# Mixer output projection split into an NSA half and a retention half, with the NSA normalisation applied after the projection; scaling and PSUM tags in the selected/window attention heads changed

A Trainium2 kernel in Tile, reviewed for correctness before it was run.

## The reference

~~~python
import jax, jax.numpy as jnp
from jax import lax
import numpy as np
D_MODEL = 1024
BATCH = 1
SEQ = 512
DEPTH = 2
NSA_HEADS = 8
NSA_HEAD_DIM = 64
NSA_KV_HEADS = 2
NSA_GROUP = NSA_HEADS // NSA_KV_HEADS
NSA_WIDTH = NSA_HEADS * NSA_HEAD_DIM
KV_WIDTH = NSA_KV_HEADS * NSA_HEAD_DIM
CMP_LEN = 32
CMP_STRIDE = 16
CMP_HIDDEN = 256
SLC_LEN = 64
SLC_TOPN = 16
WINDOW = 512
Q_BLOCK = 128
RET_HEADS = 4
RET_HEAD_DIM = 128
RET_WIDTH = RET_HEADS * RET_HEAD_DIM
RET_CHUNK = 128
MEM_LEN = 256
MEM_HEADS = 4
MEM_HEAD_DIM = D_MODEL // MEM_HEADS
D_FF = 2816
EPS = 1e-6
NEG = -1e30
IN_SIZES = (NSA_WIDTH,
            KV_WIDTH, KV_WIDTH,
            KV_WIDTH, KV_WIDTH,
            KV_WIDTH, KV_WIDTH,
            NSA_HEADS * 3,
            RET_WIDTH, RET_WIDTH, RET_WIDTH, RET_WIDTH)
IN_WIDTH = sum(IN_SIZES)
IN_OFFSETS = tuple(int(o) for o in np.cumsum(IN_SIZES)[:-1])
kernel_name = "hymba_nsa_retention_macaron"
def rms_norm(x, g):
    xf = x.astype(jnp.float32)
    y = xf * lax.rsqrt(jnp.mean(xf * xf, axis=-1, keepdims=True) + EPS)
    return (y * g.astype(jnp.float32)).astype(x.dtype)
def swiglu(x, w_gate, w_up, w_down):
    return (jax.nn.silu(x @ w_gate) * (x @ w_up)) @ w_down
def masked_softmax(s, mask):
    s = jnp.where(mask, s, NEG)
    m = jnp.max(s, axis=-1, keepdims=True)
    p = jnp.where(mask, jnp.exp(s - m), 0.0)
    return p / jnp.maximum(jnp.sum(p, axis=-1, keepdims=True), 1e-30)
def alibi_slopes(n):
    return jnp.asarray(2.0 ** (-8.0 * np.arange(1, n + 1) / n), dtype=jnp.float32)
def compress(kv, pe, w1, w2):
    B, T, G, dh = kv.shape
    nc = (T - CMP_LEN) // CMP_STRIDE + 1
    idx = np.arange(nc)[:, None] * CMP_STRIDE + np.arange(CMP_LEN)[None, :]
    blocks = kv[:, idx] + pe[None, None, :, None, :]
    flat = blocks.transpose(0, 1, 3, 2, 4).reshape(B, nc, G, CMP_LEN * dh)
    return jax.nn.silu(flat @ w1) @ w2
def nsa_mixer(q, k_cmp, v_cmp, k_slc, v_slc, k_win, v_win, gates, cmp_pe, cmp_w1, cmp_w2):
    B, T = q.shape[:2]
    G, R, dh = NSA_KV_HEADS, NSA_GROUP, NSA_HEAD_DIM
    scale = dh ** -0.5
    slopes = alibi_slopes(NSA_HEADS).reshape(G, R)
    kc = compress(k_cmp, cmp_pe[0], cmp_w1[0], cmp_w2[0])
    vc = compress(v_cmp, cmp_pe[1], cmp_w1[1], cmp_w2[1])
    nc = kc.shape[1]
    nsel = T // SLC_LEN
    n_top = min(SLC_TOPN, nsel)
    c_start_np = np.arange(nc) * CMP_STRIDE
    c_end_np = c_start_np + CMP_LEN - 1
    s_start_np = np.arange(nsel) * SLC_LEN
    s_end_np = s_start_np + SLC_LEN - 1
    overlap = jnp.asarray(np.clip(np.minimum(c_end_np[:, None], s_end_np[None, :])
                                  - np.maximum(c_start_np[:, None], s_start_np[None, :]) + 1,
                                  0, None) / CMP_LEN, dtype=jnp.float32)
    c_end = jnp.asarray(c_end_np, dtype=jnp.int32)
    c_mid = jnp.asarray(c_start_np + (CMP_LEN - 1) / 2.0, dtype=jnp.float32)
    k_blocks = k_slc.reshape(B, nsel, SLC_LEN, G, dh).transpose(0, 3, 1, 2, 4)
    v_blocks = v_slc.reshape(B, nsel, SLC_LEN, G, dh).transpose(0, 3, 1, 2, 4)
    k_win_p = jnp.pad(k_win, ((0, 0), (WINDOW, 0), (0, 0), (0, 0)))
    v_win_p = jnp.pad(v_win, ((0, 0), (WINDOW, 0), (0, 0), (0, 0)))
    nb = T // Q_BLOCK
    qb = q.reshape(B, nb, Q_BLOCK, G, R, dh).transpose(1, 0, 2, 3, 4, 5)
    gb = gates.reshape(B, nb, Q_BLOCK, G, R, 3).transpose(1, 0, 2, 3, 4, 5)
    b_ix = jnp.arange(B)[:, None, None, None]
    g_ix = jnp.arange(G)[None, None, :, None]
    jb = jnp.arange(nsel)
    def block_fn(args):
        i, qi, gi = args
        t = i * Q_BLOCK + jnp.arange(Q_BLOCK)
        tf = t.astype(jnp.float32)
        s_c = jnp.einsum('bqgrd,bngd->bgrqn', qi, kc).astype(jnp.float32) * scale
        s_c = s_c - slopes[None, :, :, None, None] * (tf[:, None] - c_mid[None, :])
        p_c = masked_softmax(s_c, (c_end[None, :] <= t[:, None])[None, None, None])
        o_c = jnp.einsum('bgrqn,bngd->bqgrd', p_c.astype(vc.dtype), vc)
        imp = jnp.einsum('bgrqn,nj->bqgj', p_c, overlap)
        cur = t // SLC_LEN
        forced = (jb[None, :] == 0) | (jb[None, :] == cur[:, None]) | (jb[None, :] == cur[:, None] - 1)
        valid = jb[None, :] <= cur[:, None]
        imp = jnp.where(forced[None, :, None, :], 1e4,
                        jnp.where(valid[None, :, None, :], imp, -1.0))
        _, idx = lax.top_k(imp, n_top)
        ks = k_blocks[b_ix, g_ix, idx].reshape(B, Q_BLOCK, G, n_top * SLC_LEN, dh)
        vs = v_blocks[b_ix, g_ix, idx].reshape(B, Q_BLOCK, G, n_top * SLC_LEN, dh)
        spos = (idx[..., None] * SLC_LEN + jnp.arange(SLC_LEN)).reshape(B, Q_BLOCK, G, 1, n_top * SLC_LEN)
        dist_s = t[None, :, None, None, None] - spos
        s_s = jnp.einsum('bqgrd,bqgmd->bqgrm', qi, ks).astype(jnp.float32) * scale
        s_s = s_s - slopes[None, None, :, :, None] * dist_s.astype(jnp.float32)
        p_s = masked_softmax(s_s, dist_s >= 0)
        o_s = jnp.einsum('bqgrm,bqgmd->bqgrd', p_s.astype(vs.dtype), vs)
        kw = lax.dynamic_slice_in_dim(k_win_p, i * Q_BLOCK, WINDOW + Q_BLOCK, axis=1)
        vw = lax.dynamic_slice_in_dim(v_win_p, i * Q_BLOCK, WINDOW + Q_BLOCK, axis=1)
        kpos = i * Q_BLOCK - WINDOW + jnp.arange(WINDOW + Q_BLOCK)
        dist_w = t[:, None] - kpos[None, :]
        mask_w = (dist_w >= 0) & (dist_w < WINDOW) & (kpos[None, :] >= 0)
        s_w = jnp.einsum('bqgrd,bkgd->bqgrk', qi, kw).astype(jnp.float32) * scale
        s_w = s_w - slopes[None, None, :, :, None] * dist_w[None, :, None, None, :].astype(jnp.float32)
        p_w = masked_softmax(s_w, mask_w[None, :, None, None, :])
        o_w = jnp.einsum('bqgrk,bkgd->bqgrd', p_w.astype(vw.dtype), vw)
        gs = jax.nn.sigmoid(gi.astype(jnp.float32))
        o = (gs[..., 0:1] * o_c.astype(jnp.float32) + gs[..., 1:2] * o_s.astype(jnp.float32)
             + gs[..., 2:3] * o_w.astype(jnp.float32))
        return o.reshape(B, Q_BLOCK, NSA_WIDTH).astype(q.dtype)
    out = lax.map(block_fn, (jnp.arange(nb), qb, gb))
    return out.transpose(1, 0, 2, 3).reshape(B, T, NSA_WIDTH)
def retention(q, k, v, g, gn_gain):
    B, T, Hr, d = q.shape
    C = RET_CHUNK
    nch = T // C
    log_g = jnp.log(1.0 - jnp.exp2(-5.0 - jnp.arange(Hr, dtype=jnp.float32)))
    pos = jnp.arange(C, dtype=jnp.float32)
    diff = pos[:, None] - pos[None, :]
    decay_mask = jnp.where(diff >= 0, jnp.exp(jnp.maximum(diff, 0.0) * log_g[:, None, None]), 0.0)
    q_dec = jnp.exp((pos + 1.0) * log_g[:, None])
    k_dec = jnp.exp((C - 1.0 - pos) * log_g[:, None])
    chunk_dec = jnp.exp(C * log_g)
    def to_chunks(a):
        return a.astype(jnp.float32).reshape(B, nch, C, Hr, d).transpose(1, 0, 3, 2, 4)
    qc, kc, vc = to_chunks(q), to_chunks(k * (d ** -0.5)), to_chunks(v)
    def step(state, xs):
        qi, ki, vi = xs
        s = jnp.einsum('bhnd,bhmd->bhnm', qi, ki) * decay_mask[None]
        inner = jnp.einsum('bhnm,bhmd->bhnd', s, vi)
        cross = jnp.einsum('bhnd,bhde->bhne', qi, state) * q_dec[None, :, :, None]
        new_state = (state * chunk_dec[None, :, None, None]
                     + jnp.einsum('bhmd,bhme->bhde', ki * k_dec[None, :, :, None], vi))
        return new_state, inner + cross
    state0 = jnp.zeros((B, Hr, d, d), jnp.float32)
    _, o = lax.scan(step, state0, (qc, kc, vc))
    o = o.transpose(1, 0, 3, 2, 4).reshape(B, T, Hr, d)
    mu = jnp.mean(o, axis=-1, keepdims=True)
    var = jnp.mean(jnp.square(o - mu), axis=-1, keepdims=True)
    o = (o - mu) * lax.rsqrt(var + EPS) * gn_gain.astype(jnp.float32).reshape(Hr, d)
    o = o.reshape(B, T, RET_WIDTH) * jax.nn.silu(g.astype(jnp.float32))
    return o.astype(q.dtype)
def hybrid_mixer(h, w_in, cmp_pe, cmp_w1, cmp_w2, nsa_out_g, ret_gn_g, w_out):
    B, T, _ = h.shape
    parts = jnp.split(h @ w_in, IN_OFFSETS, axis=-1)
    q_n, kc, vc, ks, vs, kw, vw, gates, q_r, k_r, v_r, g_r = parts
    kvs = lambda a: a.reshape(B, T, NSA_KV_HEADS, NSA_HEAD_DIM)
    o_nsa = nsa_mixer(q_n.reshape(B, T, NSA_HEADS, NSA_HEAD_DIM), kvs(kc), kvs(vc), kvs(ks), kvs(vs),
                      kvs(kw), kvs(vw), gates.reshape(B, T, NSA_HEADS, 3), cmp_pe, cmp_w1, cmp_w2)
    o_nsa = rms_norm(o_nsa, nsa_out_g)
    rs = lambda a: a.reshape(B, T, RET_HEADS, RET_HEAD_DIM)
    o_ret = retention(rs(q_r), rs(k_r), rs(v_r), g_r, ret_gn_g)
    return jnp.concatenate([o_nsa, o_ret], axis=-1) @ w_out
def memory_xattn(h, m, wq, wk, wv, wo):
    B, T, _ = h.shape
    M = m.shape[1]
    q = (h @ wq).reshape(B, T, MEM_HEADS, MEM_HEAD_DIM)
    k = (m @ wk).reshape(B, M, MEM_HEADS, MEM_HEAD_DIM)
    v = (m @ wv).reshape(B, M, MEM_HEADS, MEM_HEAD_DIM)
    s = jnp.einsum('bthd,bmhd->bhtm', q, k).astype(jnp.float32) * (MEM_HEAD_DIM ** -0.5)
    p = jax.nn.softmax(s, axis=-1)
    o = jnp.einsum('bhtm,bmhd->bthd', p.astype(v.dtype), v).reshape(B, T, D_MODEL)
    return o @ wo
def setup_inputs(seed: int = 0) -> dict:
    key = jax.random.key(seed)
    ks = jax.random.split(key, 28)
    f32 = jnp.float32
    def dense(k, shape, fan_in):
        return jax.random.normal(k, shape, f32) * (fan_in ** -0.5)
    def gain(k, n):
        return 1.0 + 0.02 * jax.random.normal(k, (DEPTH, n), f32)
    L, dh = CMP_LEN, NSA_HEAD_DIM
    return {
        "x": jax.random.normal(ks[0], (BATCH, SEQ, D_MODEL), f32),
        "mem": jax.random.normal(ks[1], (BATCH, MEM_LEN, D_MODEL), f32),
        "ffn1_pre_g": gain(ks[2], D_MODEL),
        "ffn1_w_gate": dense(ks[3], (DEPTH, D_MODEL, D_FF), D_MODEL),
        "ffn1_w_up": dense(ks[4], (DEPTH, D_MODEL, D_FF), D_MODEL),
        "ffn1_w_down": dense(ks[5], (DEPTH, D_FF, D_MODEL), D_FF),
        "ffn1_post_g": gain(ks[6], D_MODEL),
        "mix_pre_g": gain(ks[7], D_MODEL),
        "w_in": dense(ks[8], (DEPTH, D_MODEL, IN_WIDTH), D_MODEL),
        "cmp_pe": 0.5 * jax.random.normal(ks[9], (DEPTH, 2, L, dh), f32),
        "cmp_w1": dense(ks[10], (DEPTH, 2, L * dh, CMP_HIDDEN), L * dh),
        "cmp_w2": dense(ks[11], (DEPTH, 2, CMP_HIDDEN, dh), CMP_HIDDEN),
        "nsa_out_g": gain(ks[12], NSA_WIDTH),
        "ret_gn_g": gain(ks[13], RET_WIDTH),
        "w_out": dense(ks[14], (DEPTH, NSA_WIDTH + RET_WIDTH, D_MODEL), NSA_WIDTH + RET_WIDTH),
        "mix_post_g": gain(ks[15], D_MODEL),
        "xa_pre_g": gain(ks[16], D_MODEL),
        "xa_mem_g": gain(ks[17], D_MODEL),
        "xa_wq": dense(ks[18], (DEPTH, D_MODEL, D_MODEL), D_MODEL),
        "xa_wk": dense(ks[19], (DEPTH, D_MODEL, D_MODEL), D_MODEL),
        "xa_wv": dense(ks[20], (DEPTH, D_MODEL, D_MODEL), D_MODEL),
        "xa_wo": dense(ks[21], (DEPTH, D_MODEL, D_MODEL), D_MODEL),
        "xa_post_g": gain(ks[22], D_MODEL),
        "ffn2_pre_g": gain(ks[23], D_MODEL),
        "ffn2_w_gate": dense(ks[24], (DEPTH, D_MODEL, D_FF), D_MODEL),
        "ffn2_w_up": dense(ks[25], (DEPTH, D_MODEL, D_FF), D_MODEL),
        "ffn2_w_down": dense(ks[26], (DEPTH, D_FF, D_MODEL), D_FF),
        "ffn2_post_g": gain(ks[27], D_MODEL),
    }
def reference(x, mem, ffn1_pre_g, ffn1_w_gate, ffn1_w_up, ffn1_w_down, ffn1_post_g,
              mix_pre_g, w_in, cmp_pe, cmp_w1, cmp_w2, nsa_out_g, ret_gn_g, w_out, mix_post_g,
              xa_pre_g, xa_mem_g, xa_wq, xa_wk, xa_wv, xa_wo, xa_post_g,
              ffn2_pre_g, ffn2_w_gate, ffn2_w_up, ffn2_w_down, ffn2_post_g):
    for l in range(DEPTH):
        y = swiglu(rms_norm(x, ffn1_pre_g[l]), ffn1_w_gate[l], ffn1_w_up[l], ffn1_w_down[l])
        x = x + 0.5 * rms_norm(y, ffn1_post_g[l])
        y = hybrid_mixer(rms_norm(x, mix_pre_g[l]), w_in[l], cmp_pe[l], cmp_w1[l], cmp_w2[l],
                         nsa_out_g[l], ret_gn_g[l], w_out[l])
        x = x + rms_norm(y, mix_post_g[l])
        y = memory_xattn(rms_norm(x, xa_pre_g[l]), rms_norm(mem, xa_mem_g[l]),
                         xa_wq[l], xa_wk[l], xa_wv[l], xa_wo[l])
        x = x + rms_norm(y, xa_post_g[l])
        y = swiglu(rms_norm(x, ffn2_pre_g[l]), ffn2_w_gate[l], ffn2_w_up[l], ffn2_w_down[l])
        x = x + 0.5 * rms_norm(y, ffn2_post_g[l])
    return x
_drawn_inputs = setup_inputs
def setup_inputs(seed=0):
    import zlib
    import numpy as np
    out = dict(_drawn_inputs(seed))
    spreads = {}
    factors = {'ffn1_pre_g': 2.748,
     'ffn1_post_g': 3.922,
     'nsa_out_g': 3.402,
     'ret_gn_g': 6.007,
     'mix_post_g': 2.842,
     'xa_pre_g': 3.676,
     'xa_post_g': 3.446,
     'ffn2_pre_g': 5.4,
     'ffn2_post_g': 7.736}
    for name, (base, spread) in spreads.items():
        noise = np.random.default_rng([zlib.crc32(name.encode()), seed]).standard_normal(out[name].shape)
        drawn = base * np.exp(spread * noise) if base else spread * noise
        out[name] = __import__('jax').numpy.asarray(drawn.astype(out[name].dtype))
    for name, factor in factors.items():
        out[name] = (out[name] * factor).astype(out[name].dtype)
    return out
~~~

## The kernel before

This version passed the check below.

Parts that the change does not touch are left out, as marked.

~~~python
from contextlib import ExitStack
import numpy as np
import concourse.bass as bass
import concourse.tile as tile
from concourse import mybir
from concourse._compat import with_exitstack
F32 = mybir.dt.float32
F32R = mybir.dt.float32r
I32 = mybir.dt.int32
AF = mybir.ActivationFunctionType
ALU = mybir.AluOpType
AX = mybir.AxisListType
PSUM = bass.MemoryType.PSUM
P = 128
T = 512
NT = T // P
D = 1024
NC = D // P
DEPTH = 2
FF = 2816
NF = FF // P
GROUPS = ((0, 8), (8, 15), (15, 22))
HALVES = (slice(0, T // 2), slice(T // 2, T))
MEM = 256
EPS = 1e-6
NEG = -1e30
H = 8
DH = 64
NCMP = 31
RH = 4
G_F1PRE, G_F1POST, G_MIXPRE, G_MIXPOST, G_XAPRE, G_XAMEM, G_XAPOST, G_F2PRE, G_F2POST = (8 * i for i in range(9))
G_NSA, G_RET, G_W2, G_PE = 72, 76, 80, 336
NSMALL = 400
C_ID, C_ALIBI, C_VALID, C_QS = 0, 128, 640, 641
NCONST = 645
FF_UNITS = {"ffn1": ("ffn1_gu", "ffn1_dn"), "ffn2": ("ffn2_gu", "ffn2_dn")}
@with_exitstack
def trunk(ctx: ExitStack, tc: tile.TileContext, a: dict, out: bass.AP):
    nc = tc.nc
    pe, act, dve, pool = nc.tensor, nc.scalar, nc.vector, nc.gpsimd
    cp = ctx.enter_context(tc.tile_pool(name="const", bufs=1))
    wp = ctx.enter_context(tc.tile_pool(name="wts", bufs=4))
    bp = ctx.enter_context(tc.tile_pool(name="work", bufs=1))
    sp = ctx.enter_context(tc.tile_pool(name="small", bufs=12))
    pp = ctx.enter_context(tc.tile_pool(name="psum", bufs=1, space=PSUM))
    slots = {"b": 28, "xs": 16, "h": 16, "kv": 6}
    def big(name, dt=F32, shape=(P, T), tag="b"):
        return bp.tile(list(shape), dt, name=name, tag=tag, bufs=slots[tag])
    def acc(name):
        return pp.tile([P, T], F32, name=name, tag="mm", bufs=4)
    def aux(name):
        return pp.tile([P, T], F32, name=name, tag="s", bufs=4)
    def tiny(name, n, dt=F32):
        return sp.tile([P, n], dt, name=name, tag="t%d" % n, bufs=4 if n > 8 else 16)
    ones = cp.tile([P, 64], F32, name="ones")
    dve.memset(ones, 1.0)
    small = [cp.tile([P, NSMALL], F32, name=f"small{l}") for l in range(DEPTH)]
    x = [cp.tile([P, T], F32, name=f"x{c}") for c in range(NC)]
    cst = cp.tile([P, NCONST], F32, name="cst")
# ... lines 60 to 62 left out
    def unit(src, n):
        raw = wp.tile([P, 1024], F32, name="raw", tag="raw", bufs=3)[:, :n]
        nc.sync.dma_start(raw, src)
        hi = wp.tile([P, 1024], F32R, name="whi", tag="whi", bufs=3)[:, :n]
        lo = wp.tile([P, 1024], F32R, name="wlo", tag="wlo", bufs=3)[:, :n]
        act.activation(hi, raw, AF.Copy)
        dve.tensor_tensor(lo, raw, hi.bitcast(F32), op=ALU.subtract)
        return hi, lo
    def raw_unit(src, n):
        raw = wp.tile([P, 1024], F32, name="raw", tag="raw", bufs=3)[:, :n]
        nc.sync.dma_start(raw, src)
        return raw
    nc.sync.dma_start(small[0], a["small"][0])
    nc.sync.dma_start(x[0], a["xT"][0])
    first = {0: unit(a["ffn1_gu"][0, 0, 0], 1024)}
    for c in range(1, 4):
        nc.sync.dma_start(x[c], a["xT"][c])
    first[1] = unit(a["ffn1_gu"][0, 0, 1], 1024)
    for c in range(4, NC):
        nc.sync.dma_start(x[c], a["xT"][c])
# ... lines 83 to 85 left out
    for l in range(DEPTH):
        s = small[l]
        for g, lst in ((G_F1POST, half1), (G_F2POST, half2)):
            hg = cp.tile([P, NC], F32, name=f"hg{l}_{g}")
            dve.tensor_scalar(hg, s[:, g : g + NC], 0.5, None, op0=ALU.mult)
            lst.append(hg)
    def mm3(ps, ah, al, bh, bl, start, stop):
        pe.matmul(ps, ah, bh, start=start, stop=False)
        pe.matmul(ps, ah, bl, start=False, stop=False)
        pe.matmul(ps, al, bh, start=False, stop=stop)
    def split(src, name, gain=None, tag="b"):
        hi = big(name + "h", F32R, tag=tag)
        lo = big(name + "l", F32R, tag=tag)
        if gain is None:
            act.activation(hi, src, AF.Copy)
            dve.tensor_tensor(lo, src, hi.bitcast(F32), op=ALU.subtract)
        else:
            act.activation(hi, src, AF.Copy, scale=gain)
            dve.scalar_tensor_tensor(lo, src, gain, hi.bitcast(F32), op0=ALU.mult, op1=ALU.subtract)
        return hi, lo
    def newton(v, n):
        i1 = tiny("rs_i", n, I32)
        dve.tensor_scalar(i1, v.bitcast(I32), 1, None, op0=ALU.logical_shift_right)
        y = tiny("rs_y", n)
        dve.tensor_scalar(y.bitcast(I32), i1, -1.0, 1597463007.0, op0=ALU.mult, op1=ALU.add)
        for _ in range(3):
            t = tiny("rs_t", n)
# ... lines 113 to 115 left out
            y2 = tiny("rs_y", n)
            dve.scalar_tensor_tensor(y2, t2, 1.5, y, op0=ALU.add, op1=ALU.mult)
            y = y2
        return y
    def sumsq(acc_t, src, c, eng):
        if c == 0:
            n = src.shape[-1]
            acc_t = big("ssq")[:, :n]
            act.activation(acc_t, src, AF.Square)
            return acc_t
        sq = big("sq")[:, : acc_t.shape[-1]]
        act.activation(sq, src, AF.Square)
        eng.tensor_tensor(acc_t, acc_t, sq, op=ALU.add)
        return acc_t
    def rms_cols(ssq, n, width):
        nt = width // P
        ps = aux("rms_ps")
        for j in range(nt):
            pe.matmul(ps[:, j * 64 : (j + 1) * 64], ssq[:, j * P : (j + 1) * P], ones, start=True, stop=True)
        v = tiny("rms_v", nt)
        dve.tensor_scalar(v, ps[:, : nt * 64].rearrange("p (j n) -> p j n", n=64)[:, :, 0], 1.0 / n, EPS, op0=ALU.mult, op1=ALU.add)
        return newton(v, nt)
    def row_bc(cols, nt):
        ps = aux("bc_ps")
        for j in range(nt):
            pe.matmul(ps[:, j * P : (j + 1) * P], cols[:, j : j + 1].to_broadcast([P, P]), ident, start=True, stop=True)
        return ps[:, : nt * P]
    xs = []
    def split_x(c, gcols, ts_=slice(0, T)):
        if len(xs) == c:
            xs.append((big("xsh", F32R, tag="xs"), big("xsl", F32R, tag="xs")))
        hi, lo = xs[c][0][:, ts_], xs[c][1][:, ts_]
        g = gcols[:, c : c + 1]
        act.activation(hi, x[c][:, ts_], AF.Copy, scale=g)
        dve.scalar_tensor_tensor(lo, x[c][:, ts_], g, hi.bitcast(F32), op0=ALU.mult, op1=ALU.subtract)
    def gcols(l, col):
        return small[l][:, col : col + NC]
    def prenorm():
        xh, xl = [h for h, _ in xs], [lo for _, lo in xs]
        xs.clear()
        ssq, part = None, None
        for c in range(4):
            ssq = sumsq(ssq, x[c], c, pool)
        for c in range(4, NC):
            part = sumsq(part, x[c], c - 4, dve)
        dve.tensor_tensor(ssq, ssq, part, op=ALU.add)
        cols = rms_cols(ssq, D, T)
        ps = row_bc(cols, NT)
        bc = big("rstd_bc")
        act.activation(bc, ps, AF.Copy)
        return xh, xl, cols, bc
    def postnorm(y, ssq, gains, nxt, ts_=slice(0, T)):
        w = ts_.stop - ts_.start
        ps = row_bc(rms_cols(ssq[:, ts_], D, w), w // P)
        for c in range(NC):
            t = big("yn")[:, :w]
            dve.scalar_tensor_tensor(t, y[c][:, ts_], gains[:, c : c + 1], ps, op0=ALU.mult, op1=ALU.mult)
            (dve if c == 0 else pool).tensor_tensor(x[c][:, ts_], x[c][:, ts_], t, op=ALU.add)
            split_x(c, nxt, ts_)
    def out_proj(src, l, oh, ol):
        y, ssq = [], None
        for c in range(NC):
            wh, wl = unit(src[l, c], 1024)
            ps = acc("ps_o")
            for k in range(NC):
                s = slice(k * P, (k + 1) * P)
                mm3(ps, wh[:, s], wl[:, s], oh[k], ol[k], k == 0, k == NC - 1)
            ssq = sumsq(ssq, ps, c, dve if c == NC - 1 else pool)
            yc = big("y")
            dve.tensor_copy(yc, ps)
            y.append(yc)
        return y, ssq
    def out_halves(src, l, oh, ol, gains, nxt):
        y, ssq, w = [], None, {}
        for c in range(NC):
            wh, wl = unit(src[l, c], 1024)
            y.append(big("y"))
            if c >= NC - 2:
                w[c] = wh, wl
                continue
            ps = acc("ps_o")
            for k in range(NC):
                s = slice(k * P, (k + 1) * P)
                mm3(ps, wh[:, s], wl[:, s], oh[k], ol[k], k == 0, k == NC - 1)
            ssq = sumsq(ssq, ps, c, pool)
            dve.tensor_copy(y[c], ps)
        for ts_ in HALVES:
            for c in w:
                ps = acc("ps_o")[:, : T // 2]
                for k in range(NC):
                    s = slice(k * P, (k + 1) * P)
                    mm3(ps, w[c][0][:, s], w[c][1][:, s], oh[k][:, ts_], ol[k][:, ts_], k == 0, k == NC - 1)
                sq = big("sq")[:, : T // 2]
                act.activation(sq, ps, AF.Square)
                dve.tensor_tensor(ssq[:, ts_], ssq[:, ts_], sq, op=ALU.add)
                dve.tensor_copy(y[c][:, ts_], ps)
            postnorm(y, ssq, gains, nxt, ts_)
    def ffn(l, which, gains, nxt, filler=None, prep=None, halves=False):
        gu, dn = FF_UNITS[which]
        if filler:
            filler()
        xh, xl, cols, bc = prenorm()
        y, ssq = [None] * NC, None
        for gi, (f0, f1) in enumerate(GROUPS):
            hh, hl = [], []
            for f in range(f0, f1):
                w = [first.pop(b) if b in first else unit(a[gu][l, f, b], 1024) for b in range(2)]
                pss = [acc("ps_gu") for _ in range(2)]
                for ts_ in HALVES if halves and f == 0 else (slice(0, T),):
                    for (wh, wl), ps in zip(w, pss):
                        for k in range(NC):
                            s = slice(k * P, (k + 1) * P)
                            mm3(ps[:, ts_], wh[:, s], wl[:, s], xh[k][:, ts_], xl[k][:, ts_], k == 0, k == NC - 1)
                g1 = big("g1")
                dve.tensor_tensor(g1, pss[0], bc, op=ALU.mult)
                th = big("th")
                act.activation(th, g1, AF.Tanh, scale=0.5)
                u1 = big("u1")
                dve.tensor_tensor(u1, pss[1], bc, op=ALU.mult)
                dve.scalar_tensor_tensor(g1, th, 1.0, g1, op0=ALU.add, op1=ALU.mult)
                dve.scalar_tensor_tensor(u1, g1, 0.5, u1, op0=ALU.mult, op1=ALU.mult)
                h_, l_ = split(u1, "h", tag="h")
                hh.append(h_)
                hl.append(l_)
            n = f1 - f0
            last = gi == len(GROUPS) - 1
# ... lines 242 to 246 left out
            for c in range(NC):
                wh, wl = unit(a[dn][l, c][:, f0 * P : f1 * P], n * P)
                ps = acc("ps_dn")
                for k in range(n):
                    s = slice(k * P, (k + 1) * P)
                    mm3(ps, wh[:, s], wl[:, s], hh[k], hl[k], k == 0, k == n - 1)
                if gi == 0:
                    y[c] = big("y")
                    act.activation(y[c], ps, AF.Copy)
                else:
                    dve.tensor_tensor(y[c], ps, y[c], op=ALU.add)
                if last:
                    ssq = sumsq(ssq, y[c], c, dve if c == NC - 1 else pool)
        postnorm(y, ssq, gains, nxt)
    def down_halves(src, f0, n, hh, hl, y, gains):
        w = []
        for c in range(NC):
            if c < 3:
                wh, wl = unit(src[c][:, f0 * P : (f0 + n) * P], n * P)
                w.append([(wh[:, k * P : (k + 1) * P], wl[:, k * P : (k + 1) * P]) for k in range(n)])
            else:
                raw = raw_unit(src[c][:, f0 * P : (f0 + n) * P], n * P)
                parts = []
                for k0 in (0, 4):
                    m = min(4, n - k0) * P
                    tag = "kv" if c == 3 else "xs"
                    h_, l_ = big("dh", F32R, tag=tag)[:, :m], big("dl", F32R, tag=tag)[:, :m]
                    act.activation(h_, raw[:, k0 * P : k0 * P + m], AF.Copy)
                    dve.tensor_tensor(l_, raw[:, k0 * P : k0 * P + m], h_.bitcast(F32), op=ALU.subtract)
                    parts += [(h_[:, k * P : (k + 1) * P], l_[:, k * P : (k + 1) * P]) for k in range(m // P)]
                w.append(parts)
        for ts_ in HALVES:
            ssq = None
            for c in range(NC):
                ps = acc("ps_dn")[:, : T // 2]
                for k in range(n):
                    mm3(ps, w[c][k][0], w[c][k][1], hh[k][:, ts_], hl[k][:, ts_], k == 0, k == n - 1)
                dve.tensor_tensor(y[c][:, ts_], ps, y[c][:, ts_], op=ALU.add)
                ssq = sumsq(ssq, y[c][:, ts_], c, dve if c == NC - 1 else pool)
            ps = row_bc(rms_cols(ssq, D, T // 2), NT // 2)
            for c in range(NC):
                t = big("yn")[:, : T // 2]
                dve.scalar_tensor_tensor(t, y[c][:, ts_], gains[:, c : c + 1], ps, op0=ALU.mult, op1=ALU.mult)
                (dve if c % 2 == 0 else pool).tensor_tensor(x[c][:, ts_], x[c][:, ts_], t, op=ALU.add)
                nc.sync.dma_start(out[c][:, ts_], x[c][:, ts_])
    mem_rows = {}
    kv = {}
    def mem_norm():
        ssq = None
        for c in range(NC):
            m = bp.tile([P, MEM], F32, name="memc", tag="mc", bufs=3)
            nc.scalar.dma_start(m, a["memT"][c])
            ssq = sumsq(ssq, m, c, pool)
        cols = rms_cols(ssq, D, MEM)
        ps = row_bc(cols, 2)
        bc = cp.tile([P, MEM], F32, name="mem_bc")
        act.activation(bc, ps, AF.Copy)
        keep = cp.tile([P, 2], F32, name="mem_cols")
        dve.tensor_copy(keep, cols)
        mem_rows["bc"], mem_rows["cols"] = bc, keep
    def mem_split(l):
        mh, ml = [], []
        for c in range(NC):
            m = bp.tile([P, MEM], F32, name="memc", tag="mc", bufs=3)
            nc.scalar.dma_start(m, a["memT"][c])
            hl = big("memg", F32R, tag="xs").rearrange("p (s m) -> p s m", s=2)
            g = small[l][:, G_XAMEM + c : G_XAMEM + c + 1]
            act.activation(hl[:, 0], m, AF.Copy, scale=g)
            dve.scalar_tensor_tensor(hl[:, 1], m, g, hl[:, 0].bitcast(F32), op0=ALU.mult, op1=ALU.subtract)
            mh.append(hl[:, 0])
            ml.append(hl[:, 1])
        kv["m", l] = (mh, ml)
    def mem_keys(l, c0, c1):
        mh, ml = kv["m", l]
        for c in range(c0, c1):
            wh, wl = unit(a["wk"][l, c], 1024)
            ps = acc("ps_mk")[:, :MEM]
            for k in range(NC):
                s = slice(k * P, (k + 1) * P)
# ... lines 326 to 328 left out
            dve.tensor_tensor(kv["k", l, c // 2][:, c % 2], ps, mem_rows["bc"], op=ALU.mult)
    def mem_values(l, half):
        mh, ml = kv["m", l]
        ps = [acc("ps_mv") for _ in range(2)]
# ... lines 333 to 344 left out
    def mixer(l, nxt, filler=None, prep=None):
# ... lines 346 to 356 left out
        def fm_plain(j, name, tag="b"):
            t = big(name, tag=tag)
            dve.tensor_tensor(t, fm(j), bc, op=ALU.mult)
            return t
        def tm(src, n, per):
            ps = [acc("ps_tm") for _ in range(NT)]
            for k0 in range(0, NC, per):
# ... lines 364 to 372 left out
        kb = sp.tile([P, 4, 64], F32, name="kb", tag="kb", bufs=1)
# ... lines 374 to 406 left out
        def compressed(v, hid):
            w2 = sm[:, G_W2 + v * P : G_W2 + (v + 1) * P].rearrange("p (c d) -> p c d", c=2)
            if v == 0:
# ... lines 410 to 413 left out
                pool.tensor_copy(w2f.rearrange("p (c u d) -> p c u d", c=2, u=2), w2d)
                pk = aux("ps_kc")[:, :64]
                for hc in range(2):
                    pe.matmul(pk, w2f[:, hc * P : (hc + 1) * P], hid[:, hc].rearrange("p g n -> p (g n)"),
                              start=hc == 0, stop=hc == 1)
                for c in range(4):
                    g = c // 2
                    for u in range(2):
                        r = slice(u * DH, (u + 1) * DH)
                        dve.tensor_scalar(kb[r, c, u * 32 : u * 32 + 32], pk[r, g * 32 : g * 32 + 32],
                                          0.5 * 2.0 ** -(2 * c + u + 1), None, op0=ALU.mult)
            else:
                for g in range(2):
                    h4 = big("h4")[:, :256].rearrange("p (c r n) -> p c r n", c=2, r=4)
                    for r in range(4):
                        pool.tensor_copy(h4[:, :, r], hid[:, :, g])
                    pv = aux("ps_vc")[:, :DH]
                    for hc in range(2):
                        pe.matmul(pv, h4[:, hc].rearrange("p r n -> p (r n)"), w2[:, hc], start=hc == 0, stop=hc == 1)
                    for r in range(4):
                        rs = slice(r * 32, (r + 1) * 32)
                        dve.tensor_scalar(vb[rs, g, r * DH : (r + 1) * DH], pv[rs], 0.5, None, op0=ALU.mult)
        cf = [blocks(v, fm_plain(6 + v, "kvc")) for v in range(2)]
        q = []
        ph = [aux("ps_hid")[:, :64] for _ in range(2)]
        for c in range(4):
            t = big("q")
            dve.scalar_tensor_tensor(t, fm(c), cst[:, C_QS + c : C_QS + c + 1], bc, op0=ALU.mult, op1=ALU.mult)
            q.append(t)
            compress(0, cf[0], ph, c, c + 1)
        hid_k = hidden(ph)
        ph = [aux("ps_hid")[:, :64] for _ in range(2)]
        ksel = []
        for b in range(2):
            ksel.append(fm_plain(4 + b, "ksel"))
            compress(1, cf[1], ph, 2 * b, 2 * b + 2)
            if b == 0:
# ... lines 451 to 453 left out
        gates = sp.tile([P, NT, 24], F32, name="gates", tag="gates", bufs=2)
        for i, ps in enumerate(tm(a["win_vg"][l], 280, 3)):
            t = big("vsel", F32R, shape=(P, 4, 2, DH))
            pv4 = ps[:, :256].rearrange("p (u d) -> p u d", u=4)
            act.activation(t[:, :, 0], pv4, AF.Copy, scale=cols[:, i : i + 1])
            dve.scalar_tensor_tensor(t[:, :, 1], pv4, cols[:, i : i + 1], t[:, :, 0].bitcast(F32), op0=ALU.mult, op1=ALU.subtract)
            vsel.append(t)
            act.activation(gates[:, i], ps[:, 256:280], AF.Copy, scale=cols[:, i : i + 1])
        compressed(1, hid_v)
        act.activation(gates, gates, AF.Tanh, scale=0.5)
        dve.tensor_scalar(gates, gates, 0.5, 0.5, op0=ALU.mult, op1=ALU.add)
        g0 = gates[:, 0].rearrange("p (h b) -> p h b", b=3)[:, :, 0]
        dve.tensor_scalar(g0, g0, valid, None, op0=ALU.mult)
        o_nsa = [bp.tile([P, T], F32, name="onsa", tag="onsa", bufs=4) for _ in range(4)]
# ... lines 468 to 472 left out
        def cmp_attn(i):
            ps = aux("ps_cs")[:, :256]
            for c in range(4):
                pe.matmul(ps[:, c * 64 : (c + 1) * 64], q[c][:, i * P : (i + 1) * P], kb[:, c], start=True, stop=True)
            pc = big("cp")[:, :256]
            s = pc.rearrange("p (h n) -> p h n", h=H)
            dve.tensor_tensor(s, ps.rearrange("p (h n) -> p h n", h=H), tcm[i], op=ALU.add)
            m = tiny("cmx", H)
            dve.tensor_reduce(m, s, axis=AX.X, op=ALU.max)
            dve.tensor_tensor(s, s, m.unsqueeze(2).to_broadcast([P, H, 32]), op=ALU.subtract)
            act.activation(pc, pc, AF.Exp)
            sm_ = tiny("csm", H)
            dve.tensor_reduce(sm_, s, axis=AX.X, op=ALU.add)
            r = tiny("crc", H)
            dve.reciprocal(r, sm_)
# ... lines 488 to 491 left out
        def cmp_out(pcs):
            for g in range(2):
                pt = aux("ps_ct")
                for i in range(NT):
                    pe.transpose(pt[:, i * P : (i + 1) * P], pcs[i][:, g * P : (g + 1) * P], ident)
                pT = big("cpT")
                act.activation(pT, pt, AF.Copy)
                for c in range(2):
                    po = aux("ps_co")
                    pe.matmul(po, vb[:, g, c * P : (c + 1) * P], pT, start=True, stop=True)
                    act.activation(o_nsa[2 * g + c], po, AF.Copy)
        kst = {}
        def stack_keys(g):
            rows = slice(g * DH, (g + 1) * DH)
            other = slice((1 - g) * DH, (2 - g) * DH)
            for b in range(2):
                kh, kl = big("ksth", F32R), big("kstl", F32R)
                act.activation(kh[rows], ksel[b][rows], AF.Copy)
                act.activation(kh[other], ksel[b][rows], AF.Copy)
                dve.tensor_tensor(kl[rows], ksel[b][rows], kh[rows].bitcast(F32), op=ALU.subtract)
                dve.tensor_tensor(kl[other], ksel[b][rows], kh[rows].bitcast(F32), op=ALU.subtract)
                kst[b, g] = (kh, kl)
        def head_query(h):
            odd = h % 2
            own = slice(odd * DH, (odd + 1) * DH)
            oth = slice((1 - odd) * DH, (2 - odd) * DH)
            q2 = big("q2", F32R)
            src = q[h // 2][own]
            act.activation(q2[own], src, AF.Copy)
            dve.tensor_tensor(q2[oth], src, q2[own].bitcast(F32), op=ALU.subtract)
            return q2
        def head_scores(h, b, q2):
            sums = tiny("ssum", NT)
            kh, kl = kst[b, h // 4]
            pr = [None] * NT
            pr[3] = big("p")
            t = big("p")
            pr[2], pr[0] = t[:, :384], t[:, 384:]
            pr[1] = big("p")[:, :256]
            lo = None
            for i in (3, 2, 1, 0):
                n = (i + 1) * P
                nn = max(n, 256)
                if i > 1:
                    ps = aux("ps_s")
                else:
                    lo = aux("ps_s") if i == 1 else lo
                    ps = lo[:, i * 256 : (i + 1) * 256]
                qq = q2[:, i * P : (i + 1) * P]
                pe.matmul(ps[:, :nn], qq, kh[:, :nn], start=True, stop=False)
                pe.matmul(ps[:, :nn], qq, kl[:, :nn], start=False, stop=True)
                m = tiny("smx", 1)
                dve.tensor_tensor_reduce(pr[i], ps[:, :n], alibi[:, T - n :], scale=-(2.0 ** -(h + 1)), scalar=3.0e38,
                                         op0=ALU.add, op1=ALU.min, accum_out=m)
                act.activation(pr[i], pr[i], AF.Exp, bias=m, scale=-1.0, accum_out=sums[:, i : i + 1])
            rc = tiny("src", NT)
            dve.reciprocal(rc, sums)
            rg = tiny("srg", NT)
            dve.tensor_tensor(rg, rc, gates[:, :, h * 3 + 1 + b], op=ALU.mult)
            for i in range(NT):
                pool.tensor_scalar(pr[i], pr[i], rg[:, i : i + 1], None, op0=ALU.mult)
            return pr
        outs = {}
        def head_out(h, b, pr):
            g = h // 4
            if b == 0:
                outs[h] = acc("ps_po")
            po = outs[h]
            for grp in ((0,), (1, 3), (2,)):
                pt = aux("ps_pt")
                w = sum(NT - j for j in grp) * P
                if w == T:
                    hi, lo = big("pTh", F32R), big("pTl", F32R)
                else:
                    t = big("pThl", F32R)
                    hi, lo = t[:, :w], t[:, w : 2 * w]
                o, at = 0, {}
                for j in grp:
                    at[j] = o
                    for i in range(j, NT):
                        pe.transpose(pt[:, o : o + P], pr[i][:, j * P : (j + 1) * P], ident)
                        o += P
                act.activation(hi, pt[:, :w], AF.Copy)
                dve.tensor_tensor(lo, pt[:, :w], hi.bitcast(F32), op=ALU.subtract)
                for j in grp:
                    v = vsel[j][:, 2 * b + g].rearrange("p s d -> p (s d)")
                    n = (NT - j) * P
                    for part in (hi, lo):
                        pe.matmul(po[:, j * P :], v, part[:, at[j] : at[j] + n], start=b == 0 and j == 0 and part is hi,
                                  stop=b == 1 and j == 2 and part is lo)
            if b == 1:
                own = slice((h % 2) * DH, (h % 2 + 1) * DH)
                oth = slice((1 - h % 2) * DH, (2 - h % 2) * DH)
                t = big("ob")
                act.activation(t[own], po[oth], AF.Copy)
                dve.tensor_tensor(t[own], po[own], t[own], op=ALU.add)
                oi = o_nsa[h // 2][own]
                pool.tensor_tensor(oi, oi, t[own], op=ALU.add)
        cmp_out([cmp_attn(i) for i in range(NT)])
        prev = None
        for h in range(H):
            if h % 4 == 0:
                stack_keys(h // 4)
            q2 = head_query(h)
            for b in range(2):
                cur = (h, b, head_scores(h, b, q2))
                if prev:
                    head_out(*prev)
                prev = cur
        head_out(*prev)
        qr = [fm_plain(8 + h, "qr", "h") for h in range(RH)]
        kr = [fm_plain(12 + h, "kr", "h") for h in range(RH)]
        vr = []
        for i, ps in enumerate(tm(a["win_vr"][l], 512, 2)):
            t = big("vr", tag="h")
            act.activation(t, ps, AF.Copy, scale=cols[:, i : i + 1])
            vr.append(t)
        gr = []
        for i, ps in enumerate(tm(a["win_gr"][l], 512, 2)):
            t = big("gr", tag="h")
            act.activation(t, ps, AF.Copy, scale=cols[:, i : i + 1])
            gr.append(t)
        ssq = None
        for c in range(4):
            ssq = sumsq(ssq, o_nsa[c], c, pool)
        nsa_bc = row_bc(rms_cols(ssq, 512, T), NT)
        for c in range(4):
            dve.tensor_tensor(o_nsa[c], o_nsa[c], nsa_bc, op=ALU.mult)
        oh, ol = [], []
        def put(src, c):
            h_, l_ = split(src, "o", sm[:, G_NSA + c : G_NSA + c + 1], tag="h")
            oh.append(h_)
            ol.append(l_)
        def to_fm(c, tiles):
            pt = aux("ps_ot")
            for i in range(NT):
                pe.transpose(pt[:, i * P : (i + 1) * P], tiles[i], ident)
            put(pt, c)
        def ret_scores(h):
            dec = big("dec")
            nc.scalar.dma_start(dec, a["decay"][h])
            t = big("ra")
            at = [big("ra"), t[:, :384], big("ra")[:, :256], t[:, 384:]]
            for j in range(NT):
                n = T - j * P
                ps = aux("ps_rs")
                pe.matmul(ps[:, :n], kr[h][:, j * P : (j + 1) * P], qr[h][:, j * P :], start=True, stop=True)
                dve.tensor_tensor(at[j], ps[:, :n], dec[:, :n], op=ALU.mult)
            return at
        def ret_out(h, at):
            po = aux("ps_ro").rearrange("p (i e) -> p i e", i=NT)
            for i in range(NT):
                for j in range(i + 1):
                    pe.matmul(po[:, i], at[j][:, (i - j) * P : (i - j + 1) * P], vr[j][:, h * P : (h + 1) * P],
                              start=j == 0, stop=j == i)
            st = tiny("bst", 24).rearrange("p (i s) -> p i s", i=NT)
            mv = tiny("bmv", 8).rearrange("p (i s) -> p i s", i=NT)
            for i in range(NT):
                dve.bn_stats(st[:, i], po[:, i])
            for i in range(NT):
                dve.bn_aggr(mv[:, i], st[:, i])
            v = tiny("gn_v", NT)
            dve.tensor_scalar(v, mv[:, :, 1], EPS, None, op0=ALU.add)
            r = newton(v, NT)
            on = big("oret", shape=(P, NT, P))
            for i in range(NT):
                dve.tensor_scalar(on[:, i], po[:, i], mv[:, i, 0:1], r[:, i : i + 1], op0=ALU.subtract, op1=ALU.mult)
            for i in range(NT):
                dve.scalar_tensor_tensor(on[:, i], on[:, i], 0.5, gr[i][:, h * P : (h + 1) * P], op0=ALU.mult, op1=ALU.mult)
            return on
        ats = [ret_scores(h) for h in range(RH)]
        for i in range(NT):
            th = big("th")
            act.activation(th, gr[i], AF.Tanh, scale=0.5)
            dve.scalar_tensor_tensor(gr[i], th, 1.0, gr[i], op0=ALU.add, op1=ALU.mult)
        for c in range(4):
            put(o_nsa[c], c)
        ons = [ret_out(h, ats[h]) for h in range(RH)]
        for h in range(RH):
            to_fm(4 + h, [ons[h][:, i] for i in range(NT)])
        if prep:
            prep()
        y, ssq = out_proj(a["wout"], l, oh, ol)
        postnorm(y, ssq, gcols(l, G_MIXPOST), nxt)
    def xattn(l, nxt, filler=None, mid=None, prep=None, halves=False):
        kk, vv = {}, {}
        def pair(t, name):
            hi, lo = big(name + "h", F32R), big(name + "l", F32R)
            act.activation(hi, t, AF.Copy)
            dve.tensor_tensor(lo, t, hi.bitcast(F32), op=ALU.subtract)
            return hi, lo
        def split_kv(h):
            hi, lo = pair(kv["k", l, h].rearrange("p c m -> p (c m)"), "xk")
            for c in range(2):
                kk[2 * h + c] = (hi[:, c * MEM : (c + 1) * MEM], lo[:, c * MEM : (c + 1) * MEM])
            if h % 2 == 0:
                for m in range(2):
                    vv[m, h // 2] = pair(kv["v", l, m, h // 2], "xv")
        if l > 0:
            split_kv(0)
        if filler:
            filler()
        xh, xl, cols, bc = prenorm()
        oh, ol = [], []
        for h in range(4):
            if h > 0 or l == 0:
                split_kv(h)
            qs = []
            for c in range(2 * h, 2 * h + 2):
                wh, wl = unit(a["wq"][l, c], 1024)
                ps = acc("ps_xq")
                for k in range(NC):
                    s = slice(k * P, (k + 1) * P)
                    mm3(ps, wh[:, s], wl[:, s], xh[k], xl[k], k == 0, k == NC - 1)
                t = big("xq")
                dve.tensor_tensor(t, ps, bc, op=ALU.mult)
                qs.append(split(t, "xq"))
            if mid and h == 0:
                mid()
            pTh, pTl = [], []
            pn = []
            for ip in range(2):
                ps = aux("ps_xs").rearrange("p (i m) -> p i m", i=2)
                for ii in range(2):
                    i = ip * 2 + ii
                    ts_ = slice(i * P, (i + 1) * P)
                    for c in range(2):
                        k_h, k_l = kk[2 * h + c]
                        mm3(ps[:, ii], qs[c][0][:, ts_], qs[c][1][:, ts_], k_h, k_l, c == 0, c == 1)
                m = tiny("xmx", 2)
                dve.tensor_reduce(m, ps, axis=AX.X, op=ALU.max)
# ... lines 723 to 731 left out
                for ii in range(2):
                    dve.tensor_scalar(p_[:, ii], p_[:, ii], rc[:, ii : ii + 1], None, op0=ALU.mult)
                pn.append(p_)
            for m in range(2):
                pt = aux("ps_xt")
                for i in range(NT):
                    pe.transpose(pt[:, i * P : (i + 1) * P], pn[i // 2][:, i % 2, m * P : (m + 1) * P], ident)
                h_, l_ = split(pt, "xpT")
                pTh.append(h_)
                pTl.append(l_)
            for c in range(2):
                f = 2 * h + c
                ps = aux("ps_xo")
                fs = slice((f % 4) * P, (f % 4 + 1) * P)
                for m in range(2):
                    v_h, v_l = vv[m, f // 4]
                    mm3(ps, v_h[:, fs], v_l[:, fs], pTh[m], pTl[m], m == 0, m == 1)
                h_, l_ = split(ps, "xo", tag="h")
                oh.append(h_)
                ol.append(l_)
        if prep:
            prep()
        if halves:
            out_halves(a["wo"], l, oh, ol, gcols(l, G_XAPOST), nxt)
        else:
            y, ssq = out_proj(a["wo"], l, oh, ol)
            postnorm(y, ssq, gcols(l, G_XAPOST), nxt)
    def keys(l, c0, c1):
# ... lines 760 to 785 left out
def _consts():
# ... lines 787 to 794 left out
    decay = []
    for h in range(RH):
        gamma = 1.0 - 2.0 ** (-5.0 - h)
        e = c - p
        decay.append(np.where(e >= 0, gamma ** np.maximum(e, 0), 0.0) * P ** -0.5)
    t = (np.arange(NT)[None, :] * P + p)[:, :, None, None]
    n = np.arange(32)[None, None, None, :]
# ... lines 802 to 837 left out
def kernel(**inputs):
# ... lines 839 to 842 left out
    for name, v in layout(inputs).items():
        arrays[f"in_{name}_dram"] = v
        aps[name] = nc.dram_tensor(f"in_{name}_dram", v.shape, mybir.dt.from_np(v.dtype), kind="ExternalInput").ap()
    out = nc.dram_tensor("out_0_dram", (NC, P, T), F32, kind="ExternalOutput").ap()
# ... lines 847 to 852 left out
~~~

## The change

The mixer's output projection no longer waits for the normalised NSA output. The raw NSA heads, times their gain, are split into hi/lo pairs right after attention, and the per-token RMS factor multiplies the projected NSA half, where it is a factor per column. The first four output blocks run their NSA halves ahead, so TensorE has work while the retention half is finished, and the retention half is then projected and added. In the heads, the probability scaling moves from GpSimd to VectorE, and the `ps_po` accumulator moves to the other PSUM tag to leave `mm` free.

~~~diff
--- before.py
+++ after.py
@@ -183,8 +183,40 @@
             ssq = sumsq(ssq, ps, c, dve if c == NC - 1 else pool)
             yc = big("y")
             dve.tensor_copy(yc, ps)
             y.append(yc)
+        return y, ssq
+    def out_mixed(src, l, parts, bc):
+        (h1, l1), (h2, l2) = parts
+        y, ssq = [], None
+        w = {}
+        def half(c, oh, ol, k0):
+            wh, wl = w[c]
+            ps = acc("ps_o")
+            for k in range(4):
+                s = slice((k0 + k) * P, (k0 + k + 1) * P)
+                mm3(ps, wh[:, s], wl[:, s], oh[k], ol[k], k == 0, k == 3)
+            return ps
+        def scaled(c):
+            t = big("yn")
+            ps = half(c, h1, l1, 0)
+            dve.tensor_tensor(t, ps, bc(), op=ALU.mult)
+            return t
+        def both(c, t):
+            nonlocal ssq
+            ps = half(c, h2, l2, 4)
+            yc = big("y")
+            dve.tensor_tensor(yc, ps, t, op=ALU.add)
+            ssq = sumsq(ssq, yc, c, dve if c == NC - 1 else pool)
+            y.append(yc)
+        for c in range(4):
+            w[c] = unit(src[l, c], 1024)
+        ts = [scaled(c) for c in range(4)]
+        for c in range(4):
+            both(c, ts[c])
+        for c in range(4, NC):
+            w[c] = unit(src[l, c], 1024)
+            both(c, scaled(c))
         return y, ssq
     def out_halves(src, l, oh, ol, gains, nxt):
         y, ssq, w = [], None, {}
         for c in range(NC):
@@ -548,15 +580,15 @@
             dve.reciprocal(rc, sums)
             rg = tiny("srg", NT)
             dve.tensor_tensor(rg, rc, gates[:, :, h * 3 + 1 + b], op=ALU.mult)
             for i in range(NT):
-                pool.tensor_scalar(pr[i], pr[i], rg[:, i : i + 1], None, op0=ALU.mult)
+                dve.tensor_scalar(pr[i], pr[i], rg[:, i : i + 1], None, op0=ALU.mult)
             return pr
         outs = {}
         def head_out(h, b, pr):
             g = h // 4
             if b == 0:
-                outs[h] = acc("ps_po")
+                outs[h] = aux("ps_po")
             po = outs[h]
             for grp in ((0,), (1, 3), (2,)):
                 pt = aux("ps_pt")
                 w = sum(NT - j for j in grp) * P
@@ -598,8 +630,21 @@
                 if prev:
                     head_out(*prev)
                 prev = cur
         head_out(*prev)
+        def put(src, c, tag="h"):
+            return split(src, "o", sm[:, G_NSA + c : G_NSA + c + 1], tag=tag)
+        nsa = [put(o_nsa[c], c, "b") for c in range(4)]
+        ssq = None
+        for c in range(4):
+            ssq = sumsq(ssq, o_nsa[c], c, dve if c == 3 else pool)
+        nsa_bc = []
+        def nsa_row():
+            if not nsa_bc:
+                t = big("nsa_bc")
+                act.activation(t, row_bc(rms_cols(ssq, 512, T), NT), AF.Copy)
+                nsa_bc.append(t)
+            return nsa_bc[0]
         qr = [fm_plain(8 + h, "qr", "h") for h in range(RH)]
         kr = [fm_plain(12 + h, "kr", "h") for h in range(RH)]
         vr = []
         for i, ps in enumerate(tm(a["win_vr"][l], 512, 2)):
@@ -610,24 +655,13 @@
         for i, ps in enumerate(tm(a["win_gr"][l], 512, 2)):
             t = big("gr", tag="h")
             act.activation(t, ps, AF.Copy, scale=cols[:, i : i + 1])
             gr.append(t)
-        ssq = None
-        for c in range(4):
-            ssq = sumsq(ssq, o_nsa[c], c, pool)
-        nsa_bc = row_bc(rms_cols(ssq, 512, T), NT)
-        for c in range(4):
-            dve.tensor_tensor(o_nsa[c], o_nsa[c], nsa_bc, op=ALU.mult)
-        oh, ol = [], []
-        def put(src, c):
-            h_, l_ = split(src, "o", sm[:, G_NSA + c : G_NSA + c + 1], tag="h")
-            oh.append(h_)
-            ol.append(l_)
         def to_fm(c, tiles):
             pt = aux("ps_ot")
             for i in range(NT):
                 pe.transpose(pt[:, i * P : (i + 1) * P], tiles[i], ident)
-            put(pt, c)
+            return put(pt, c)
         def ret_scores(h):
             dec = big("dec")
             nc.scalar.dma_start(dec, a["decay"][h])
             t = big("ra")
@@ -663,16 +697,13 @@
         for i in range(NT):
             th = big("th")
             act.activation(th, gr[i], AF.Tanh, scale=0.5)
             dve.scalar_tensor_tensor(gr[i], th, 1.0, gr[i], op0=ALU.add, op1=ALU.mult)
-        for c in range(4):
-            put(o_nsa[c], c)
         ons = [ret_out(h, ats[h]) for h in range(RH)]
-        for h in range(RH):
-            to_fm(4 + h, [ons[h][:, i] for i in range(NT)])
+        ret = [to_fm(4 + h, [ons[h][:, i] for i in range(NT)]) for h in range(RH)]
         if prep:
             prep()
-        y, ssq = out_proj(a["wout"], l, oh, ol)
+        y, ssq = out_mixed(a["wout"], l, [zip(*nsa), zip(*ret)], nsa_row)
         postnorm(y, ssq, gcols(l, G_MIXPOST), nxt)
     def xattn(l, nxt, filler=None, mid=None, prep=None, halves=False):
         kk, vv = {}, {}
         def pair(t, name):
~~~

## The check

The check is the build for the chip, then a run in the instruction-level simulator with its race detector on. The run must end, and the outputs must be finite and agree with the reference within bounds. The ways it can end:

A. it passes
B. a data race: two accesses to the same memory (SBUF, PSUM or DRAM) that nothing orders, a PSUM bank conflict among them
C. a semaphore race: a wait that different increments can meet, or an increment or clear that is not ordered with a wait and can change what the wait sees
D. deadlock or hang: instructions wait on each other for ever, whether the build finds the cycle, the simulator stops, or the run times out
E. NaN or inf turns up in an output or on the way
F. wrong values: finite, but they differ from the reference by more than the check allows
G. a read of memory that was never written or still holds another tile's data, or an access out of bounds
H. the build refuses the kernel: no space, an operand or instruction that the hardware rules do not allow, or a check of the builder such as low-precision accumulation
I. the chip stops the program with an error

## The review, before the run

**Algebra.** In `y`, partitions are output features and columns are tokens. The NSA RMS factor depends only on the token, so `dve.tensor_tensor(t, ps, bc(), op=ALU.mult)` after the projection equals scaling `o_nsa` before it. The gain is per input feature and stays in `put`. Retention uses `G_NSA + 4 + h`, which lands on `G_RET = 76` as before. Weight columns split as k0 = 0 and k0 = 4, four blocks each. Safe.

**Python scoping.** `zip(*nsa)` unpacks into `(h1, l1)`. `nsa_row` closes over the mixer's `ssq`, which is rebound only after `out_mixed` returns, so it sees the NSA sum. `nsa_bc` is built once. Safe.

**PSUM tag `s` (4 banks).** `outs[h] = aux("ps_po")` now lives from `head_out(h, 0)` to `head_out(h, 1)`, across `head_scores(h+1, 0)`. In program order one `ps_po` is live, plus one `ps_s` or one `ps_pt`. Only one `ps_po` is open at a time, since `head_out(h, 1)` precedes `head_out(h+1, 0)`. Each tile fills its own 2 KiB bank, so no `start` in another tile clears the bits of the open `ps_po` group. Safe.

**Tag `b` (28 slots).** After attention, `nsa` holds 8 and the NSA `ssq` 1. The four `ret_scores` add 12, plus one `dec`, which gives 22. In `ret_out` four `oret` arrive while `ats` drain. In `out_mixed` the peak is about 20: 8 `nsa`, 1 `nsa_bc`, 8 `y`, one `yn`, `ssq` and `sq`. Safe.

**Tag `h` (16 slots).** `qr`, `kr`, `vr` and `gr` fill exactly 16. The four retention pairs are written after `ret_out`, when all of those are dead. Safe.

**Pool to VectorE.** `dve.tensor_scalar(pr[i], pr[i], rg[:, i : i + 1], ...)` is in place on fp32 SBUF, with a fp32 per-partition scalar starting on the same partition. `scaled` and `both` each read one PSUM and one SBUF tensor, which VectorE allows. Safe.

**Weight tiles `whi` and `wlo` (3 slots each).** This is the place that deserves the least trust. `unit` allocates `name="whi", tag="whi", bufs=3` and the same for `wlo`. The `bufs=4` on the pool is overridden, and the change leaves `unit` alone.

`out_mixed` does `for c in range(4): w[c] = unit(src[l, c], 1024)`. Each of these units is read twice: its first four k-blocks in `scaled(c)` and its last four in `both(c, ts[c])`. All four `scaled` calls come before the first `both`. In program order four `whi` and four `wlo` tiles are therefore live at once, against three slots.

Following the waits:
- `w[0]`, `w[1]` and `w[2]` take the three slots.
- The first write of `w[3]`, `act.activation(hi, raw, AF.Copy)`, needs the release of `w[0]`.
- `w[0]` is released only after the matmuls of `both(0)`.
- Those matmuls first-write the fifth `ps_o` tile of `out_mixed` in tag `mm`.
- The fourth `ps_o` belongs to `scaled(3)`. Tiles of one tag are first written in code order, so it must go first.
- `scaled(3)` reads `w[3]`.

The cycle is `w[3]` → release of `w[0]` → `both(0)` → `scaled(3)` → `w[3]`. The four `mm` banks do not help, because the ordering of first writes blocks `both(0)`, not a lack of banks.

The older code stays inside this limit: `down_halves` keeps exactly three units (`if c < 3`) and puts the rest in other tags, and `out_halves` retains two. The later loop `for c in range(4, NC)` finishes each unit before the next and would be fine. Only if the scheduler could start `both(0)` ahead of `scaled(3)` within tag `mm` would the kernel get through, and then nothing else found here would make it fail.

Chances: A 8%, B 1%, C 1%, D 85%, E 1%, F 1%, G 1%, H 2%, I 0%.

Forecast: D.

## The result

The version deadlocked.

~~~text
DeadlockException: Deadlock detected!
Tile memc_7208 (needed by I-7209, InstDMACopy from kernel.py::343) is waiting for a slot of tag 'mc' of pool 'work' (bufs=3); all of that tag's slots are held by memc_7193, memc_7198, memc_7203.
Tile whi_5841 (needed by I-5843, InstActivation from kernel.py::68) is waiting for a slot of tag 'whi' (without tag= or offset=, a tile's tag is its name) of pool 'wts' (bufs=3); all of that tag's slots are held by whi_5823, whi_5829, whi_5835.
Tile raw_6090 (needed by I-6091, InstDMACopy from kernel.py::65) is waiting for a slot of tag 'raw' (without tag= or offset=, a tile's tag is its name) of pool 'wts' (bufs=3); all of that tag's slots are held by raw_5839, raw_6012, raw_6051.
If the tiles on a line above must be live at the same time, raise bufs= for their tag or give some of them another tag.
  line 878, in kernel: with tile.TileContext(nc) as tc:
~~~

## The repair

A later version passed the same check. Against the failing version:

~~~diff
--- before.py
+++ after.py
@@ -202,24 +202,24 @@
             dve.tensor_tensor(t, ps, bc(), op=ALU.mult)
             return t
         def both(c, t):
             nonlocal ssq
             ps = half(c, h2, l2, 4)
             yc = big("y")
             dve.tensor_tensor(yc, ps, t, op=ALU.add)
             ssq = sumsq(ssq, yc, c, dve if c == NC - 1 else pool)
             y.append(yc)
-        for c in range(4):
+        for c in range(3):
             w[c] = unit(src[l, c], 1024)
-        ts = [scaled(c) for c in range(4)]
-        for c in range(4):
+        ts = [scaled(c) for c in range(3)]
+        for c in range(3):
             both(c, ts[c])
-        for c in range(4, NC):
+        for c in range(3, NC):
             w[c] = unit(src[l, c], 1024)
             both(c, scaled(c))
         return y, ssq
     def out_halves(src, l, oh, ol, gains, nxt):
         y, ssq, w = [], None, {}
         for c in range(NC):
             wh, wl = unit(src[l, c], 1024)
             y.append(big("y"))
             if c >= NC - 2:
~~~

## Why

**The fault** is three statements of `out_mixed`, set against the slot count in `unit`:

- `for c in range(4):` with `w[c] = unit(src[l, c], 1024)`
- `ts = [scaled(c) for c in range(4)]`
- `for c in range(4):` with `both(c, ts[c])`

`unit` gives each weight block a `whi` and a `wlo` tile with `bufs=3`. Each block is read twice: blocks 0 to 3 of its columns in `scaled(c)` and blocks 4 to 7 in `both(c, ts[c])`. All four `scaled` calls stand before the first `both`, so in code order four blocks are live in three slots.

**Code order.** The order is `unit` 0, 1, 2, 3, then `scaled` 0 to 3, then `both` 0 to 3. The holders are the blocks of c = 0, 1, 2. The waiter is c = 3, later in code than the holders but earlier than their last readers.

1. The `whi` tile of c = 3 needs a slot of c = 0, 1 or 2. Each is free only after the matmuls of its `both`, and the first of these in tag `mm` is `both(0)`.
2. `both(0)` first-writes the fifth `ps_o` tile. The fourth belongs to `scaled(3)`, and tiles of one tag are first written in code order. Tag `b` adds no such edge: the `y` of `both(0)` is written after its matmuls, and the matmuls are the last readers of the block of c = 0.
3. `scaled(3)` reads the block of c = 3, so the cycle closes.

**The message.** One `unit` call makes six numbers: raw tile, DMA, `whi`, `wlo`, activation, subtract. `whi_5823`, `whi_5829`, `whi_5835` and `whi_5841` are six apart, as four `unit` calls in a row must be. `I-5843`, from line 68, is the `act.activation(hi, raw, AF.Copy)` that would write the fourth.

The `raw` line follows from this one. `raw_5839` belongs to the same fourth call, and its readers are the stuck activation and the subtract after it. A trip of the last loop makes 6 + 15 + 18 = 39 numbers, and `raw_6012`, `raw_6051` and `raw_6090` are 39 apart. They are c = 4, 5 and 6. The first two wait for `whi` slots behind c = 3, and the third finds no `raw` slot. Line 343 is the `memT` load in `mem_split`, whose tile numbers are higher, so it is later work. What blocks its readers is not printed.

**The repair** changes the three ranges from 4 to 3 and starts the last loop at 3. Blocks 0, 1 and 2 now fill the three slots. `scaled` and `both` finish on them with no fourth block needed, and from c = 3 each block is fully used before the next is required. This cures the fault: live blocks equal slots, and nothing in the check is relaxed. All four changed lines belong to it, and none is unrelated. The price is three NSA halves run ahead instead of four.

The repair leaves the other edits of the change alone: `ps_po` in tag `s`, the scaling on VectorE, the `nsa` pairs in tag `b`, and the late row scale. The repaired version passed with them, so they did not cause the failure.

**Not settled.** The tool does not print what held `both(0)` back; the `mm` edge is worked out from the code. It does not name the layer. Raising `bufs` to 4 for `whi` and `wlo`, as the message suggests, is not run, and whether SBUF has room for it is not shown.

## On a chip

The build ends in `DeadlockException`, so no program reaches a chip and no wrong data can result. The need itself is real: the code as ordered wants four weight blocks in three slots, and while tag `mm` keeps its first writes in code order none of the three can be freed. This rests on the code and the tool message.

## The review in hindsight

The forecast of D was right, and the cause named is the one in the message: `whi` with three slots held and a fourth tile waiting. The deciding step was counting live tiles from first write to last read: "All four `scaled` calls come before the first `both`. In program order four `whi` and four `wlo` tiles are therefore live at once, against three slots." The review then asked whether `both(0)` could run early and free a slot, and closed that with the order of first writes in tag `mm`. Without that step, four live tiles in code order would not yet have been a proof.

It left a chance that the scheduler might start `both(0)` ahead of `scaled(3)` within tag `mm`, and it was right to name that as the point the argument rests on. Tag `b` gives no second edge, since the `y` of `both(0)` is written after the matmuls that release `w[0]`.

## What to carry to other kernels

When a change splits one use of a loaded tile into two passes over a loop, count the tiles live between the first pass and the second, and compare the number with the `bufs` on that tag in the helper that allocates it. Then check whether the second pass could start early to free a slot; first writes of another shared tag in code order may forbid it. In a deadlock report with several lines, find the waiter whose holders' last readers come after it in code, and check whether the remaining lines merely queue behind it.
